# A change to a kernel

A Trainium2 kernel in raw Bass. Each change is traced through the code before it is run; then its result is given, and at the end why.

## The inputs

From the reference program:

~~~python
D_MODEL = 1024
BATCH = 1
SEQ = 1024
DEPTH = 2
DEC_BATCH = 8
DEC_SEQ = 8
PAST_LEN = 1024
PAGE_SIZE = 128
N_A_LAYERS = DEPTH // 2
N_B_LAYERS = DEPTH - N_A_LAYERS
N_HEADS = 16
HEAD_DIM = D_MODEL // N_HEADS
CONV_WIDTH = 3
D_FF = -(-8 * D_MODEL // (3 * 256)) * 256
PLE_DIM = 256
Q_BLOCK = 128
EPS = 1e-6
FORGET_BIAS_INIT = 3.0
kernel_name = "yoco_shortconv_forgetting_attn_step"
_drawn_inputs = setup_inputs
def setup_inputs(seed: int = 0) -> dict:
    key = jax.random.key(seed)
    ks = jax.random.split(key, 28)
    n_pages = PAST_LEN // PAGE_SIZE
    n_used = DEC_BATCH * n_pages
    n_pool = n_used + n_used // 4
    def nrm(k, shape, scale):
        return jax.random.normal(k, shape, jnp.float32) * scale
    return {
        'x_prompt': nrm(ks[0], (BATCH, SEQ, D_MODEL), 1.0),
        'x_sample': nrm(ks[1], (DEC_BATCH, DEC_SEQ, D_MODEL), 1.0),
        'state_conv': nrm(ks[2], (N_A_LAYERS, DEC_BATCH, CONV_WIDTH - 1, D_MODEL), 1.0),
        'cache_k': nrm(ks[3], (n_pool, PAGE_SIZE, N_HEADS, HEAD_DIM), 1.0),
        'cache_v': nrm(ks[4], (n_pool, PAGE_SIZE, N_HEADS, HEAD_DIM), 1.0),
        'cache_logf': jax.nn.log_sigmoid(FORGET_BIAS_INIT + nrm(ks[5], (n_pool, PAGE_SIZE, N_HEADS), 1.0)),
        'page_table': jax.random.permutation(ks[6], n_pool)[:n_used].reshape(DEC_BATCH, n_pages).astype(jnp.int32),
        'p_prompt': nrm(ks[7], (DEPTH, BATCH, SEQ, PLE_DIM), 1.0),
        'p_sample': nrm(ks[8], (DEPTH, DEC_BATCH, DEC_SEQ, PLE_DIM), 1.0),
        'norm_g': 1.0 + nrm(ks[9], (DEPTH, 4, D_MODEL), 0.02),
        'w_in': nrm(ks[10], (N_A_LAYERS, D_MODEL, 3 * D_MODEL), D_MODEL ** -0.5),
        'w_conv': nrm(ks[11], (N_A_LAYERS, CONV_WIDTH, D_MODEL), CONV_WIDTH ** -0.5),
        'w_out': nrm(ks[12], (N_A_LAYERS, D_MODEL, D_MODEL), D_MODEL ** -0.5),
        'g_kv': 1.0 + nrm(ks[13], (D_MODEL,), 0.02),
        'w_k': nrm(ks[14], (D_MODEL, D_MODEL), D_MODEL ** -0.5),
        'w_v': nrm(ks[15], (D_MODEL, D_MODEL), D_MODEL ** -0.5),
        'w_f': nrm(ks[16], (D_MODEL, N_HEADS), D_MODEL ** -0.5),
        'b_f': FORGET_BIAS_INIT + nrm(ks[17], (N_HEADS,), 0.1),
        'w_q': nrm(ks[18], (N_B_LAYERS, D_MODEL, D_MODEL), D_MODEL ** -0.5),
        'w_o': nrm(ks[19], (N_B_LAYERS, D_MODEL, D_MODEL), D_MODEL ** -0.5),
        'w_gate': nrm(ks[20], (DEPTH, D_MODEL, D_FF), D_MODEL ** -0.5),
        'w_up': nrm(ks[21], (DEPTH, D_MODEL, D_FF), D_MODEL ** -0.5),
        'w_down': nrm(ks[22], (DEPTH, D_FF, D_MODEL), D_FF ** -0.5),
        'w_ple': nrm(ks[23], (DEPTH, PLE_DIM, D_MODEL), PLE_DIM ** -0.5),
        'w_ple_gate': nrm(ks[24], (DEPTH, D_MODEL, D_MODEL), D_MODEL ** -0.5),
    }
def setup_inputs(seed=0):
    import zlib
    import numpy as np
    out = dict(_drawn_inputs(seed))
    spreads = {}
    factors = {'g_kv': 2.74}
    for name, (base, spread) in spreads.items():
        noise = np.random.default_rng([zlib.crc32(name.encode()), seed]).standard_normal(out[name].shape)
        drawn = base * np.exp(spread * noise) if base else spread * noise
        out[name] = __import__('jax').numpy.asarray(drawn.astype(out[name].dtype))
    for name, factor in factors.items():
        out[name] = (out[name] * factor).astype(out[name].dtype)
    return out
~~~

## The kernel

This version passes the check below. Parts that the changes do not touch are left out, as marked.

~~~python
from contextlib import ExitStack
import concourse.bass as bass
from concourse import mybir
F32 = mybir.dt.float32
F32R = mybir.dt.float32r
I32 = mybir.dt.int32
ALU = mybir.AluOpType
ACT = mybir.ActivationFunctionType
AX_X = mybir.AxisListType.X
ds = bass.ds
P = 128
D = 1024
C = D // P
SEQ = 1024
NB, NQ = 8, 8
NS = NB * NQ
T = SEQ + NS
H, DH = 16, 64
D_FF = 2816
PLE = 256
PAGE, NPG, POOL = 128, 8, 80
EPS = 1e-6
SCALE = DH ** -0.5
MASKED = -1e30
TILES = [(0, 384), (384, 384), (768, T - 768)]
NT = len(TILES)
# ... lines 27 to 33 stand in the diff
for _name, _ns, _nb in STAGES:
    SLAB0[_name], BLK0[_name] = _s, _b
    _s, _b = _s + _ns, _b + _nb
SLABS, BLKS = _s, _b
RAWS = 3
HLS = 2
ACCS = 2 * NT
# ... lines 41 to 45 left out
ROW_G, ROW_KV, ROW_CONV, ROW_STATE, NVEC = 0, 8, 9, 12, 28
REG = C * T * 4
B0 = 16640
A_H, A_XH, A_XL, A_Y, A_G = (B0 + i * REG for i in range(5))
A_RAW = B0 + 5 * REG
A_WH = A_RAW + RAWS * 4096
A_STG = A_WH + HLS * 4096
A_RB = A_STG + 8192
A_MISC = A_RB + 4352
def trunk(nc, ins, outs):
# ... lines 56 to 60 left out
    kT_dram = nc.dram_tensor("kT_scratch", [D, T], F32).ap()
    fsum_dram = nc.dram_tensor("fsum_scratch", [2, H, SEQ], F32R).ap()
    def sb(name, shape, dt, off):
        return nc.alloc_sbuf_tensor_at(name, shape, dt, offset=off)
    h = sb("h", [P, C, T], F32, A_H)
    xs_hi = sb("xs_hi", [P, C, T], F32R, A_XH)
# ... lines 67 to 73 stand in the diff
    w_lo = [sb(f"w_lo{i}", [P, 1024], F32R, A_RAW + 4096 * i) for i in range(RAWS)]
    bgate = sb("bgate", [P, C, T], F32, A_Y)
    mix_hi = sb("mix_hi", [P, C, T], F32R, A_Y)
    zconv = sb("zconv", [P, C, T], F32, A_G)
    mix_lo = sb("mix_lo", [P, C, T], F32R, A_G)
    NPAD = SEQ + 2
    cup = sb("cup", [P, NPAD + NB * (NQ + 2)], F32, A_STG)
# ... lines 81 to 85 left out
    rbB = sb("rbB", [P, T], F32, A_RB)
# ... lines 87 to 103 left out
    rows_out = [sb(f"rows_out{i}", [P, D], F32, A_STG + 4096 * i) for i in range(2)]
    off = A_MISC
    def misc(name, shape, dt=F32):
        nonlocal off
        n = 4
        for s in shape[1:]:
            n *= s
        t = sb(name, shape, dt, off)
        off += (n + 31) // 32 * 32
        assert off <= 229344
        return t
    vecT = misc("vecT", [P, C, NVEC])
    ident = misc("ident", [P, P])
    ones = misc("ones", [P, 1])
    eps_c = misc("eps_c", [P, 1])
    tok_dev = misc("tok_dev", [P, TOKS * NT])
    tok_inv = misc("tok_inv", [P, TOKS * NT])
    warm = misc("warm", [P, 5])
# ... lines 122 to 127 stand in the diff
    ident_r = sb("ident_r", [P, P], F32R, off + 1024)
    wf_raw = misc("wf_raw", [P, C, H])
    wf_hi = misc("wf_hi", [P, C, H], F32R)
    wf_lo = misc("wf_lo", [P, C, H], F32R)
    lf = misc("lf", [P, NTB, H])
    bf = misc("bf", [H, 1])
    ptab = misc("ptab", [1, NB * NPG], I32)
    segm = misc("segm", [H, NS])
    one16 = misc("one16", [H, 1])
    fsum_new = misc("fsum_new", [H, NS])
# ... lines 138 to 145 stand in the diff
    q_high = [sb(f"q_high{i}", [DH + 4, SEQ], F32R, A_XH + 16384 * i + 12288) for i in range(2)]
# ... lines 147 to 177 stand in the diff
    SSUM = {"n_ffn0": ssum, "n_kv": ssum_kv, "n_ffn1": ssum}
    PSQ = {"n_ffn0": psq, "n_kv": psq_kv, "n_ffn1": psq}
    with ExitStack() as ctx:
        psum = ctx.enter_context(nc.psum_tensor("psum", [P, 8, 512], F32))
        def sem(name):
            return ctx.enter_context(nc.semaphore(name))
        def acc(b, t):
            return psum[:, 3 * (b % 2) + t, 0:TILES[t][1]]
        raw_landed = [sem(f"raw_landed{i}") for i in range(RAWS)]
        hi_ready = sem("hi_ready")
        lo_ready = sem("lo_ready")
        slab_used = sem("slab_used")
        acc_ready = sem("acc_ready")
        acc_free = sem("acc_free")
# ... lines 192 to 196 left out
        tr_act, tr_dve = sem("tr_act"), sem("tr_dve")
        rows_stored = [sem(f"rows_stored{i}") for i in range(2)]
# ... lines 199 to 229 left out
        kT_stored = sem("kT_stored")
        wf_landed, wf_hi_s, wf_lo_s = sem("wf_landed"), sem("wf_hi_s"), sem("wf_lo_s")
        f_acc, f_z = sem("f_acc"), sem("f_z")
        f_act, f_step = sem("f_act"), sem("f_step")
        f_stored = sem("f_stored")
# ... lines 235 to 240 stand in the diff
        aug_landed = [sem(f"aug_landed{i}") for i in range(2)]
        low_split = sem("low_split")
        s_ready, s_max, exp_done = sem("s_ready"), sem("s_max"), sem("exp_done")
        pt_ready, pt_act, pt_dve = sem("pt_ready"), sem("pt_act"), sem("pt_dve")
        pv_done, rinv_s, o_taken = sem("pv_done"), sem("rinv_s"), sem("o_taken")
# ... lines 246 to 248 left out
        kpage_landed = [sem(f"kpage_landed{i}") for i in range(NPG)]
        vpage_landed = [sem(f"vpage_landed{i}") for i in range(NPG)]
# ... lines 251 to 261 left out
        TR_X, TR_K, TR_V = 0, NTB, 2 * NTB
        ROWS0 = {TR_K: 0, TR_V: NTB - 8}
        QBS = (7, 6, 1, 0, 5, 4, 3, 2)
        NI = len(QBS)
# ... lines 266 to 275 left out
        S_AT = (0, 2, 4, 0, 1, 3, 0, 2)
# ... lines 277 to 284 left out
            return [(g, 0, nb)] if nb <= 4 else [(g, 0, 4), (g + 1, 4, nb - 4)]
        def groups_through(i):
# ... lines 287 to 292 stand in the diff
            if isinstance(b, int) and b == 0:
                return 13, 7, 6
# ... lines 295 to 327 left out
        def _(sp):
            def cols(w, c0, n=P, k=C):
                return w[:, ds(c0, n)].rearrange("(k p) n -> p k n", p=P)
            def load(n, src, k, width, i=None, per=0):
                slot = n % RAWS
                if n in (SLAB0["ffn0"] + 1, SLAB0["ffn1"] + 1) and i is None:
                    sp.wait_ge(acc_ready, ready(BLK0["out" if n < SLAB0["o"] else "o"] + 6, 2, True))
                elif i is not None:
                    sp.wait_ge(slab_used, i * per + n)
                elif n >= RAWS:
                    sp.wait_ge(slab_used, n)
                sp.dma_start(raw[slot][:, :].rearrange("p (k n) -> p k n", k=k), src)\
                    .then_inc(raw_landed[slot], 16)
            def plain(name, w, skip=0, take=C):
                for m in range(skip, take):
                    load(SLAB0[name] + m, cols(w, m * P), C, P)
# ... lines 344 to 368 left out
            def ple(layer):
                rows = w_ple[layer].rearrange("(k p) n -> p k n", p=P)
                for u in range(2):
                    load(SLAB0[f"pp{layer}"] + u, rows[:, :, u * 512:(u + 1) * 512], 2, 512)
                plain(f"pg{layer}", w_ple_gate[layer])
            ffn("ffn0", 0)
# ... lines 375 to 385 stand in the diff
                sp.dma_start(kpage[pg][:, :], k_pages[ds(page, 1)].rearrange("o t d -> (o t) d"))\
# ... lines 387 to 398 stand in the diff
                    sp.wait_ge(rows_stored[1], 16 * 5)
                if g >= 4:
                    for q in range((g - 4) * 6, min((g - 3) * 6, NB * NPG)):
                        page = sp.value_load(ptab[0:1, q:q + 1], min_val=0, max_val=POOL - 1)
                        sp.dma_start(lf_page[:, q, :], cache_logf[ds(page, 1)].rearrange("o t h -> (o t) h"))\
                            .then_inc(lfpage_landed, 16)
            sp.wait_ge(pv_done, NPAIRS)
            for pg in range(4, NPG):
                load_k(0, pg)
            with sp.Fori(1, NB) as b:
                for pg in range(NPG):
                    sp.wait_ge(kpage_used, b * NPG + (pg + 1 - NPG))
# ... lines 411 to 421 left out
        def _(pool):
# ... lines 423 to 425 left out
            for tb, (t0, n) in enumerate(TOKB):
                dst = x_nat[:, tb, :] if tb < 8 else xs_nat[:, :]
# ... lines 428 to 468 left out
            def store_rows(tr0, prompt, sample):
                for tb, (t0, n) in enumerate(TOKB):
                    pool.wait_ge(tr_act, tr0 + tb + 1)
                    pool.wait_ge(tr_dve, tr0 + tb + 1)
                    dst = prompt[t0:t0 + n, :] if tb < 8 else sample
                    r = ROWS0[tr0] + tb
                    pool.dma_start(dst, rows_out[r % 2][0:n, :]).then_inc(rows_stored[r % 2], 16)
            pool.wait_ge(acc_free, ACCS + NT * (BLK0["k"] + 8))
            pool.dma_start(kT_dram.rearrange("(c p) t -> p c t", p=P), y[:, :, :]).then_inc(kT_stored, 16)
            pool.wait_ge(f_step, 2)
            pool.dma_start(logf_prompt[0].rearrange("(b p) h -> p b h", p=P), lf[:, 0:8, :])\
                .then_inc(f_stored, 16)
            pool.dma_start(logf_sample.rearrange("b t h -> (b t) h"), lf[P - NS:P, 8, :]).then_inc(f_stored, 16)
# ... lines 482 to 485 left out
            mask(causal[:, :], [[-1, P]], 0, 1)
            pool.wait_ge(f_step, 7)
# ... lines 488 to 494 stand in the diff
                queries = qo[DH * hh:DH * hh + DH, mm, 0:SEQ]
                if g > 1:
                    pool.wait_ge(s_ready, NI * (g - 1))
                for half in range(2):
                    part = slice(DH * half, DH * half + DH)
                    pool.dma_start(k_hh[hh][part, :], keys).then_inc(head_landed[hh], 16)
                    pool.dma_start(q_hl[hh][part, :], queries).then_inc(head_landed[hh], 16)
                pool.dma_start(q_high[hh][0:DH, :], queries).then_inc(head_landed[hh], 16)
            def load_rows(g):
                for t, r in ((k_low, DH), (q_high, DH + 2)):
                    pool.dma_start(t[g % 2][r:r + 2, :], fsum_dram[:, g, :]).then_inc(aug_landed[g % 2], 16)
            def low_parts(g):
# ... lines 507 to 516 stand in the diff
                t0, n = TOKB[tb]
                pool.wait_ge(tr_act, TR_V + tb + 1)
                pool.wait_ge(tr_dve, TR_V + tb + 1)
                if tb < 8:
                    pool.dma_start(v_prompt[0, t0:t0 + n].rearrange("t h d -> t (h d)"), v_keys[:, tb, :])\
                        .then_inc(v_stored, 16)
                else:
                    pool.dma_start(v_sample.rearrange("b t h d -> (b t) (h d)"), rows_out[NTB % 2][0:n, :])\
                        .then_inc(rows_stored[NTB % 2], 16)
            load_head(0)
            pool.wait_ge(consts, 6)
            pool.wait_ge(fs_stored, 32)
# ... lines 529 to 534 stand in the diff
            low_parts(1)
            store_v(8)
            v_pages = cache_v.rearrange("n t h d -> n t (h d)")
            def load_v(b):
                for pg in range(NPG):
                    pool.wait_ge(spv_done, b * (NPG + 1) + (pg + 1))
                    page = pool.value_load(ptab[0:1, ds(b * NPG + pg, 1)], min_val=0, max_val=POOL - 1)
# ... lines 542 to 546 left out
            pool.memset(nexpand[:, :], 0.0).then_inc(consts, 1)
# ... lines 548 to 592 left out
        def _(act_e):
            A = nc.scalar.activation
            def hi(n, gain=None, i=None, per=0, multiplied=None):
                out, src = w_hi[n % HLS], raw[n % RAWS]
                if i is None:
                    act_e.wait_ge(raw_landed[n % RAWS], n // RAWS * 16 + 16)
                    if multiplied is None:
                        act_e.wait_ge(slab_used, n + 1)
                    else:
                        act_e.wait_ge(acc_ready, multiplied)
                else:
                    act_e.wait_ge(raw_landed[n % RAWS], i * (per // RAWS * 16) + (n // RAWS * 16 + 16))
                    act_e.wait_ge(slab_used, i * per + (n + 1))
                if gain is None:
                    A(out[:, :], src[:, :], ACT.Copy).then_inc(hi_ready, 1)
                else:
                    for c in range(C):
# ... lines 610 to 615 stand in the diff
            def block_squares(name, src, m, done, count):
                act_e.wait_ge(done, count)
                if m >= 3:
                    act_e.wait_ge(psq_added, PSQ0[name][1] + m - 2)
                dst = SSUM[name] if m == 0 else PSQ[name][m % 2]
                A(dst[:, :], src[:, m, :], ACT.Square).then_inc(psq_ready, 1)
# ... lines 622 to 628 left out
            def joint(name, y_, squares, post_row, pre_row, ffn_slab):
                b, n0, b0 = JOINT[name], SLAB0[name], BLK0[name]
                def take(m, t):
# ... lines 632 to 635 left out
                    dst = ssum if m == 0 else squares[m % 2]
# ... lines 637 to 639 left out
                def high(t, half):
                    t0, n = TILES[t]
                    act_e.wait_ge(h_dve, 6 * b + 2 * t + half + 1)
                    for c in range(4 * half, 4 * half + 4):
                        ins = A(xs_hi[:, c, t0:t0 + n], h[:, c, t0:t0 + n], ACT.Copy,
                                scale=vecT[:, c, pre_row:pre_row + 1])
# ... lines 646 to 719 left out
            def x_squares(t):
# ... lines 721 to 729 left out
                A(x_dev[:, 3 * t:3 * t + 3], x_sum[:, 3 * t:3 * t + 3], ACT.Sqrt, bias=eps_c[:, :], scale=1.0 / D)\
                    .then_inc(x_std, 1)
            def x_row_kept(t):
                t0, n = TILES[t]
                act_e.wait_ge(x_row, t + 1)
                A(rbB[:, t0:t0 + n], psum[:, 6 + t % 2, 0:n], ACT.Copy).then_inc(x_kept, 1)
            def row(tr0, tb, bank=None):
# ... lines 737 to 745 stand in the diff
            act_e.wait_ge(consts, 3)
            A(warm[:, 4:5], eps_c[:, :], ACT.Sqrt)
            for tb in range(3):
# ... lines 749 to 752 left out
            A(vecT[:, :, :].rearrange("p c n -> p (c n)"), psum[:, 6, 0:C * NVEC], ACT.Copy).then_inc(vec_done, 1)
# ... lines 754 to 778 left out
            def ffn(layer):
# ... lines 780 to 812 left out
                def last_gained(t):
                    t0, nn = TILES[t]
                    act_e.wait_ge(last_squared, NT * layer + t + 1)
                    A(y[:, C - 1, t0:t0 + nn], y[:, C - 1, t0:t0 + nn], ACT.Copy,
                      scale=vecT[:, C - 1, post_row:post_row + 1]).then_inc(y_gained, 1)
# ... lines 818 to 941 left out
            hi_run(SLAB0["k"] + 3, 5, ROW_KV)
            hi_run(SLAB0["q"], 1, ROW_G + 4)
            act_e.wait_ge(f_z, NT + 1)
            A(flog[:, :], fz[:, :], ACT.Abs).then_inc(f_act, 1)
            act_e.wait_ge(f_act, 1)
            A(flog[:, :], flog[:, :], ACT.Exp, scale=-1.0).then_inc(f_act, 1)
# ... lines 948 to 973 stand in the diff
                    act_e.wait_ge(pt_ready, groups_through(i - 2))
                A(prob[i % 2][:, 0:(QBS[i % NI] + 1) * P], s_view(i), ACT.Exp, bias=nmx[:, i % 4:i % 4 + 1],
                  accum_out=rsum[:, i % 16:i % 16 + 1]).then_inc(exp_done, 1)
            def take_probT(i):
                for g, kb, nb in groups(i):
                    if g % 2 == 0:
# ... lines 980 to 982 left out
                        A(probT[i % 4][:, kb:kb + nb, :], psum[:, 5, 0:nb * P].rearrange("p (c t) -> p c t", c=nb),
                          ACT.Copy).then_inc(pt_act, 1)
# ... lines 985 to 1015 left out
            def out_back(b):
                act_e.wait_ge(so_tr, b + 1)
                cols = ds(b * NQ + SEQ, NQ)
# ... lines 1019 to 1057 left out
        def _(dve):
# ... lines 1059 to 1061 left out
            def lo(n, gain=None, i=None, per=0):
                part_hi, part = w_hi[n % HLS], raw[n % RAWS]
                out = w_lo[n % RAWS]
                dve.wait_ge(hi_ready, n + 1 if i is None else i * per + (n + 1))
                if gain is None:
                    V.tensor_tensor(out[:, :], part[:, :], part_hi[:, :].bitcast(F32), ALU.subtract).then_inc(lo_ready, 1)
                else:
                    for c in range(C):
                        k = slice(c * P, (c + 1) * P)
# ... lines 1071 to 1076 stand in the diff
            def tile_ready(blk, t, last=False, two=False, second=0):
                dve.wait_ge(acc_ready, ready(blk, t, two, second))
                if last:
                    dve.sem_inc(slab_used, 1)
# ... lines 1081 to 1087 left out
            dve.sem_inc(acc_free, ACCS)
# ... lines 1089 to 1095 left out
            def x_low(t):
                t0, n = TILES[t]
                dve.wait_ge(tr_dve, 3 * t + 3)
                dve.wait_ge(xs_hi_ready, XS0["in"] + t + 1)
                for c in range(C):
                    ins = V.scalar_tensor_tensor(xs_lo[:, c, t0:t0 + n], h[:, c, t0:t0 + n], vecT[:, c, ROW_G:ROW_G + 1],
                                                 xs_hi[:, c, t0:t0 + n].bitcast(F32), ALU.mult, ALU.subtract)
                ins.then_inc(xs_ready, 1)
            def x_inverse(t):
                dve.wait_ge(x_std, t + 1)
                V.reciprocal(x_inv[:, 3 * t:3 * t + 3], x_dev[:, 3 * t:3 * t + 3]).then_inc(x_ready, 1)
            def row(tr0, tb, bank=None):
# ... lines 1108 to 1116 stand in the diff
            V.memset(x_sum[:, :], 0.0).then_inc(x_zero, 1)
            for tb in range(6):
                take_in(tb)
# ... lines 1120 to 1122 left out
            for tb in range(6, NTB):
# ... lines 1124 to 1131 left out
            with dve.Fori(0, C // 2) as i:
                for u in range(2):
                    m = i * 2 + u
                    mm = ds(m, 1)
# ... lines 1136 to 1140 left out
                    def after(k):
# ... lines 1142 to 1188 left out
                    dve.sem_inc(conv_step, 1)
                    after(CONV_STEPS - 1)
                    dve.sem_inc(conv_step, 1)
                    dve.wait_ge(z_hi, i * 2 + (u + 1))
                    V.tensor_tensor(f(mix_lo[:, mm, :]), f(zconv[:, mm, :]), f(mix_hi[:, mm, :]).bitcast(F32), ALU.subtract)\
                        .then_inc(mix_ready, 1)
            def plain(name, dst, gain_next, scale=None, gain=None, squares=None, after=None, skip=0,
                      scale_of=None):
                n0, b0 = SLAB0[name], BLK0[name]
                for m in range(C):
                    if m < skip or scale_of and m == skip:
# ... lines 1200 to 1206 stand in the diff
                            if t == 1:
                                lo_run(n0 + skip + 1, 1, gain)
                            scale_of(t)
                        tile_ready(b0 + m, t, t == NT - 1 and not (scale_of and m == 0))
                        if scale is None:
                            V.tensor_copy(dst[:, m, t0:t0 + n], acc(b0 + m, t)).then_inc(acc_free, 1)
                        else:
                            V.scalar_tensor_tensor(dst[:, m, t0:t0 + n], acc(b0 + m, t), scale, rbB[:, t0:t0 + n],
                                                   ALU.mult, ALU.mult).then_inc(acc_free, 1)
                    if squares and m > 1:
                        add_squares(squares, m - 1)
                    if after:
                        after(m)
                if squares:
                    add_squares(squares, C - 1)
# ... lines 1222 to 1525 left out
            for t, (t0, n) in enumerate(TILES):
                dve.wait_ge(f_acc, t + 1)
                V.tensor_tensor(fz[:, t0:t0 + n], psum[0:H, 6 + t % 2, 0:n], rbB[0:H, t0:t0 + n], ALU.mult).then_inc(f_z, 1)
            dve.wait_ge(f_z, NT)
            V.tensor_scalar(fz[:, :], fz[:, :], bf[:, 0:1], None, ALU.add).then_inc(f_z, 1)
            dve.wait_ge(f_act, 3)
            V.scalar_tensor_tensor(flog[:, :], fz[:, :], 0.0, flog[:, :], ALU.min, ALU.subtract)\
                .then_inc(f_step, 1)
            def key_row(m):
                if m == 0:
                    dve.wait_ge(f_tr, 1)
# ... lines 1537 to 1571 stand in the diff
            def take_probT(i):
                for g, kb, nb in groups(i):
                    if g % 2:
# ... lines 1575 to 1579 left out
            def inverse(g):
                dve.wait_ge(exp_done, NI * (g + 1))
                c = NI * (g % 2)
                V.reciprocal(rinv[:, c:c + NI, 0], rsum[:, c:c + NI]).then_inc(rinv_s, 1)
# ... lines 1584 to 1609 left out
            def queries(b, par):
                cols = ds(b * NQ + SEQ, NQ)
# ... lines 1612 to 1635 left out
            def out_back(b):
                dve.wait_ge(so_tr, b + 1)
                cols = ds(b * NQ + SEQ, NQ)
# ... lines 1639 to 1696 left out
        def _(pe):
            M = nc.tensor.matmul
# ... lines 1699 to 1702 left out
            def slab(n, i=None, per=0):
                pe.wait_ge(lo_ready, n + 1 if i is None else i * per + (n + 1))
            def weights(n, k):
                return w_hi[n % HLS][:, k], w_lo[n % RAWS][:, k]
            def tile_in_parts(blocks, xh, xl, xs0, t):
                t0, n = TILES[t]
                pe.wait_ge(xs_hi_ready, xs0 + t + 1)
                for out, sl in blocks:
                    for c in range(C):
                        wh, wl = weights(sl, slice(c * P, (c + 1) * P))
# ... lines 1713 to 1738 left out
            def transposes_in(tr0, src_of):
                for tb, (t0, n) in enumerate(TOKB):
                    g = tr0 + tb
                    if g >= 3:
                        pe.wait_ge(tr_act, g - 2)
                        pe.wait_ge(tr_dve, g - 2)
                    for half in range(2):
                        for c in range(4):
                            ins = src_of(tb, t0, n, half, c, 2 * (g % 3) + half)
                        ins.then_inc(tr_ready, 1)
# ... lines 1749 to 1829 left out
            def plain(name, xh, xl, xs0=None, after=None, start=0, stop=C, after_tile=None):
                for m in range(start, stop):
                    slab(SLAB0[name] + m)
                    block8(BLK0[name] + m, m, SLAB0[name] + m, xh, xl, xs0, after_tile)
                    if after:
                        after(m)
# ... lines 1836 to 1948 left out
            def ffn(layer):
# ... lines 1950 to 1987 left out
                def down(n, blk, chunks, par, last=False):
                    pe.wait_ge(hid_ready, chunks * NT + NT)
                    for s in range(2):
                        slab(n + s)
                        for m in range(4):
                            for t, (t0, nn) in enumerate(TILES):
                                pe.wait_ge(acc_free, blk * NT + ((4 * s + m) * NT + t + 1))
                                for c in range(2):
                                    wh, wl = weights(n + s, slice(c * 512 + m * P, c * 512 + (m + 1) * P))
# ... lines 1997 to 2006 left out
            def ple(layer):
                n0, b0 = SLAB0[f"pg{layer}"], BLK0[f"pg{layer}"]
                q = TOKS * layer + 2 * NT
                def embedded(m, t):
                    (t0, n), g = TILES[t], emb_item(layer, m, t)
                    pe.wait_ge(acc_free, g + 1)
                    for c in range(2):
                        wh, wl = weights(n0 - 2 + m // 4, slice(c * 512 + (m % 4) * P, c * 512 + (m % 4 + 1) * P))
# ... lines 2015 to 2039 left out
                for m in range(1, C):
                    slab(n0 + m)
                    for t, (t0, n) in enumerate(TILES):
                        g = gate_item(layer, m, t)
                        pe.wait_ge(acc_free, g + 1)
                        for c in range(C):
                            wh, wl = weights(n0 + m, slice(c * P, (c + 1) * P))
# ... lines 2047 to 2085 left out
            def out_of(src):
                def go(tb, t0, n, half, c, bank):
                    return nc.tensor.transpose(psum[0:n, bank, c * P:(c + 1) * P], src[:, 4 * half + c, t0:t0 + n],
                                               ident[:, :])
                return go
            def key_row(tb):
                g, (t0, n) = TR_K + tb, TOKB[tb]
                if tb == 0:
                    pe.wait_ge(f_step, 1)
# ... lines 2095 to 2097 left out
                    ins.then_inc(f_tr, 1)
                    pe.wait_ge(f_step, 2)
                pe.wait_ge(tr_act, g)
                pe.wait_ge(tr_dve, g)
                for half in range(2):
                    for c in range(4):
                        ins = out_of(y)(tb, t0, n, half, c, 6 + half)
                    ins.then_inc(tr_ready, 1)
# ... lines 2106 to 2117 stand in the diff
                    ins = nc.tensor.transpose(psum[0:H, 6 + tb // 4, (tb % 4) * P:(tb % 4 + 1) * P], lf[:, tb, :],
# ... lines 2119 to 2129 stand in the diff
                g, qb = i // NI, QBS[i % NI]
                hh, b = g % 2, S_AT[i % NI]
                if i % NI == 0:
                    pe.wait_ge(aug_landed[hh], 32 * (g // 2 + 1))
# ... lines 2134 to 2172 left out
            def spread(g):
                pe.wait_ge(rinv_s, g + 1)
                pe.wait_ge(pt_act, HEADG // 2 * (g + 1) + (1 if g < H - 1 else 0))
                for k in range(0, NI, 2):
                    for u in range(2):
                        qb = QBS[k + u]
# ... lines 2179 to 2186 stand in the diff
                transpose_probs(i)
                if i % 2 == 0 and i:
# ... lines 2189 to 2193 left out
            pe.sem_inc(st_ready, 3)
            pe.sem_inc(spv_done, NPG + 1)
# ... lines 2196 to 2335 left out
    arrays, ins, outs = {}, [], []
# ... lines 2337 to 2345 left out
~~~

## The check

Each version is built for the chip and then run in the instruction-level simulator with its race detector on. The run must end, and the outputs must be finite and agree with the reference within bounds. A version can fail by a data race, a semaphore race, a deadlock, NaN or inf, wrong values, a read of memory that it has not written, or a refusal by the build. The simulator fills memory that was never written with NaN and refuses most reads of bytes that still belong to an earlier tile.

## Change 1, to the kernel above

~~~diff
--- before.py
+++ after.py
@@ -27,7 +27,7 @@
 TOKB = [(128 * i, 128) for i in range(8)] + [(SEQ, NS)]
 NTB = len(TOKB)
 STAGES = [("in", 24, 24), ("out", 8, 8), ("ffn0", 66, 132), ("pp0", 2, 8), ("pg0", 8, 8),
-          ("k", 8, 8), ("q", 8, 8), ("v", 8, 8), ("o", 8, 8), ("ffn1", 66, 132), ("pp1", 2, 8),
+          ("k", 8, 8), ("q", 8, 8), ("v", 24, 6), ("o", 8, 8), ("ffn1", 66, 132), ("pp1", 2, 8),
           ("pg1", 8, 8)]
 SLAB0, BLK0 = {}, {}
 _s = _b = 0
@@ -67,7 +67,6 @@
     xs_lo = sb("xs_lo", [P, C, T], F32R, A_XL)
     y_mix = sb("y_mix", [P, C, T], F32, A_XH)
     y = sb("y", [P, C, T], F32, A_Y)
-    vT = sb("vT", [P, C, T], F32, A_Y)
     qo = sb("qo", [P, C, T], F32, A_G)
     raw = [sb(f"raw{i}", [P, 1024], F32, A_RAW + 4096 * i) for i in range(RAWS)]
     w_hi = [sb(f"w_hi{i}", [P, 1024], F32R, A_WH + 4096 * i) for i in range(HLS)]
@@ -122,6 +121,7 @@
     x_sum = misc("x_sum", [P, NTB])
     x_dev = misc("x_dev", [P, NTB])
     x_inv = misc("x_inv", [P, NTB])
+    v_inv = misc("v_inv", [P, NTB])
     convT = misc("convT", [P, C, 2 + 2 * NB])
     causal = sb("causal", [P, P], F32, off)
     causal_r = sb("causal_r", [P, P], F32R, off + 512)
@@ -138,8 +138,9 @@
     conv_rows = sb("conv_rows", [2 + 2 * NB, D], F32, A_STG)
     fz = sb("fz", [H, T], F32, A_G + 6 * T * 4)
     flog = sb("flog", [H, T], F32, A_G + 7 * T * 4)
-    k_raw = sb("k_raw", [P, SEQ], F32, A_RAW + 4096)
-    q_raw = sb("q_raw", [P, SEQ], F32, A_WH + 4096)
+    raw_first = sb("raw_first", [P, SEQ], F32, A_XL + 4736)
+    raw_next = sb("raw_next", [P, SEQ], F32, A_RAW)
+    aug = sb("aug", [P, SEQ], F32, A_RB)
     k_hh = [sb(f"k_hh{i}", [P, SEQ], F32R, A_XH + 16384 * i) for i in range(2)]
     k_low = [sb(f"k_low{i}", [DH + 4, SEQ], F32R, A_XH + 16384 * i + 4096) for i in range(2)]
     q_hl = [sb(f"q_hl{i}", [P, SEQ], F32R, A_XH + 16384 * i + 8192) for i in range(2)]
@@ -147,31 +148,31 @@
     fsum = sb("fsum", [H, SEQ], F32, A_STG)
     fsum_hi = sb("fsum_hi", [H, SEQ], F32R, A_STG + 4096)
     fsum_lo = sb("fsum_lo", [H, SEQ], F32R, A_STG)
-    prob = [sb(f"prob{i}", [P, SEQ], F32, A_Y + 4736 + 4096 * i) for i in range(2)]
+    prob = [sb(f"prob{i}", [P, SEQ], F32, A_XL + 4736 + 4096 * i) for i in range(2)]
     probT = [sb(f"probT{i}", [P, 8, P], F32, off) for i, off in
-             enumerate((A_Y, A_Y + 12928, A_Y + 17024, A_Y + 29792))]
-    v_keys = sb("v_keys", [P, 8, D], F32, A_XL)
-    nmx = sb("nmx", [P, 8], F32, A_Y + 4608)
-    rsum = sb("rsum", [P, 2 * 8], F32, A_Y + 4096)
-    rinv = sb("rinv", [P, 2 * 8, 1], F32, A_Y + 4160)
-    rinv_row = sb("rinv_row", [P, 512], F32, A_XL + 32768)
+             enumerate((A_XL, A_XL + 12928, A_XL + 17024, A_XL + 29792))]
+    v_keys = sb("v_keys", [P, 8, D], F32, A_Y)
+    nmx = sb("nmx", [P, 8], F32, A_XL + 4608)
+    rsum = sb("rsum", [P, 2 * 8], F32, A_XL + 4096)
+    rinv = sb("rinv", [P, 2 * 8, 1], F32, A_XL + 4160)
+    rinv_row = sb("rinv_row", [P, 512], F32, A_Y + 32768)
     NK = NPG * PAGE
     kT = [sb(f"kT{i}", [P, C, 512], F32, A_XH + 16384 * i) for i in range(2)]
-    v_page = sb("v_page", [P, NPG, D], F32, A_XL)
-    sprob = sb("sprob", [P, NK + NS], F32, A_Y)
+    v_page = sb("v_page", [P, NPG, D], F32, A_Y)
+    sprob = sb("sprob", [P, NK + NS], F32, A_XL)
     o_rows = sb("o_rows", [P, 2 * P], F32, A_STG + 2560)
-    sstat = sb("sstat", [P, 8], F32, A_Y + 4704)
+    sstat = sb("sstat", [P, 8], F32, A_XL + 4704)
     kpage = [sb(f"kpage{i}", [P, D], F32, off) for i, off in
-             enumerate([A_RAW, A_RAW + 8192, A_WH, A_RB] + [A_Y + 4736 + 4096 * i for i in range(4)])]
-    k_newT = sb("k_newT", [P, C, NS], F32, A_Y + 21120)
+             enumerate([A_RAW + 4096, A_RAW + 8192, A_WH, A_RB] + [A_XL + 4736 + 4096 * i for i in range(4)])]
+    k_newT = sb("k_newT", [P, C, NS], F32, A_XL + 21120)
     lf_page = sb("lf_page", [P, NB * NPG, H], F32, A_STG + 4096)
-    nexpand = sb("nexpand", [H, P], F32, A_Y + 23680)
-    qsel = sb("qsel", [NQ, P], F32, A_Y + 24192)
-    wmask = sb("wmask", [NQ, 120], F32, A_Y + 24704)
-    cum_new = [sb(f"cum_new{i}", [H, NS], F32, A_Y + 25184 + 256 * i) for i in range(2)]
-    v_new = sb("v_new", [NS, D], F32, A_Y + 25696)
-    sprobT = sb("sprobT", [P, NPG + 1, P], F32, A_Y + 29792)
-    cum = sb("cum", [H, NK], F32, A_RAW + 4096)
+    nexpand = sb("nexpand", [H, P], F32, A_XL + 23680)
+    qsel = sb("qsel", [NQ, P], F32, A_XL + 24192)
+    wmask = sb("wmask", [NQ, 120], F32, A_XL + 24704)
+    cum_new = [sb(f"cum_new{i}", [H, NS], F32, A_XL + 25184 + 256 * i) for i in range(2)]
+    v_new = sb("v_new", [NS, D], F32, A_XL + 25696)
+    sprobT = sb("sprobT", [P, NPG + 1, P], F32, A_XL + 29792)
+    cum = sb("cum", [H, NK], F32, A_RAW)
     lf_pageT = sb("lf_pageT", [H, NK], F32, A_WH + 4096)
     QW = 32
     qdiag = [sb(f"qdiag{i}", [P, C, QW], F32, A_STG + 512 + 1024 * i) for i in range(2)]
@@ -235,6 +236,7 @@
         f_tr = sem("f_tr")
         fs_stored = sem("fs_stored")
         v_stored = sem("v_stored")
+        v_col, v_col_kept = sem("v_col"), sem("v_col_kept")
         aug_one, mask_ready = sem("aug_one"), sem("mask_ready")
         head_landed = [sem(f"head_landed{i}") for i in range(2)]
         head_raw_landed = sem("head_raw_landed")
@@ -287,6 +289,16 @@
             return groups(i)[-1][0] + 1
         def o_view(u, qb):
             return psum[DH * u:DH * u + DH, 7, P * (qb // 2):P * (qb // 2) + P]
+        V_PASSES, V_UNITS = 3, 6
+        V0 = SLAB0["v"]
+        V_END = NT * (BLK0["v"] + 6)
+        def v_unit_ready(tb, half):
+            return NT * BLK0["v"] + 2 * tb + half + 1
+        def v_slab_used(s):
+            return HLS + V0 + s + 1
+        V_FIRST_CHUNKS = 2 * C + 4
+        def head_raw(g):
+            return raw_next if g else raw_first
         def ready(blk, t, two=False, second=0):
             return blk * NT + (2 * t + second + 1 if two else second * NT + t + 1)
         def st_before(b):
@@ -375,11 +387,12 @@
             ple(0)
             plain("k", w_k)
             plain("q", w_q[0])
-            plain("v", w_v)
+            for k in range(V_PASSES * C):
+                load(V0 + k, w_v[(k % C) * P:(k % C + 1) * P, :].rearrange("p (o n) -> p o n", o=1), 1, D)
             sp.dma_start(ptab[:, :], page_table.rearrange("(o b) n -> o (b n)", o=1)).then_inc(tab_landed, 16)
             sp.wait_ge(tab_landed, 16)
-            sp.wait_ge(acc_ready, NT * (BLK0["v"] + 8))
             sp.wait_ge(kT_stored, 16)
+            sp.wait_ge(slab_used, v_slab_used(V_FIRST_CHUNKS - 1))
             k_pages = cache_k.rearrange("n t h d -> n t (h d)")
             def load_k(b, pg):
                 page = sp.value_load(ptab[0:1, ds(b * NPG + pg, 1)], min_val=0, max_val=POOL - 1)
@@ -387,12 +400,14 @@
                     .then_inc(kpage_landed[pg], 16)
             for g in range(H):
                 hh, mm = g % 2, g // 2
-                if g:
+                if g == 1:
+                    sp.wait_ge(acc_ready, V_END)
+                elif g:
                     sp.wait_ge(low_split, 2 * g)
-                sp.dma_start(k_raw[0:DH, :], kT_dram[DH * g:DH * g + DH, 0:SEQ]).then_inc(head_raw_landed, 16)
-                sp.dma_start(q_raw[DH:P, :], qo[DH * hh:DH * hh + DH, mm, 0:SEQ]).then_inc(head_raw_landed, 16)
+                sp.dma_start(head_raw(g)[0:DH, :], kT_dram[DH * g:DH * g + DH, 0:SEQ]).then_inc(head_raw_landed, 16)
+                sp.dma_start(head_raw(g)[DH:P, :], qo[DH * hh:DH * hh + DH, mm, 0:SEQ]).then_inc(head_raw_landed, 16)
                 if g == 2:
-                    sp.wait_ge(acc_free, ACCS + NT * (BLK0["v"] + 8))
+                    sp.wait_ge(acc_free, ACCS + V_END)
                     for pg in range(4):
                         load_k(0, pg)
                 if g == 4:
@@ -488,7 +503,7 @@
             pool.dma_start(fsum_dram[0], fsum_hi[:, :]).then_inc(fs_stored, 16)
             pool.dma_start(fsum_dram[1], fsum_lo[:, :]).then_inc(fs_stored, 16)
             pool.wait_ge(kT_stored, 16)
-            pool.wait_ge(acc_ready, NT * (BLK0["v"] + 8))
+            pool.wait_ge(slab_used, v_slab_used(V_FIRST_CHUNKS - 1))
             def load_head(g):
                 hh, mm = g % 2, g // 2
                 keys = kT_dram[DH * g:DH * g + DH, 0:SEQ]
@@ -507,10 +522,10 @@
                 hh = g % 2
                 pool.wait_ge(head_raw_landed, 32 * (g + 1))
                 pool.wait_ge(head_landed[hh], 80 * (g // 2 + 1))
-                nc.gpsimd.tensor_tensor(k_low[hh][0:DH, :], k_raw[0:DH, :], k_hh[hh][0:DH, :].bitcast(F32), ALU.subtract)\
+                nc.gpsimd.tensor_tensor(k_low[hh][0:DH, :], head_raw(g)[0:DH, :], k_hh[hh][0:DH, :].bitcast(F32), ALU.subtract)\
                     .then_inc(low_split, 1)
                 pool.wait_ge(low_split, 2 * g + 1)
-                nc.gpsimd.tensor_tensor(q_hl[hh][DH:P, :], q_raw[DH:P, :], q_hl[hh][DH:P, :].bitcast(F32), ALU.subtract)\
+                nc.gpsimd.tensor_tensor(q_hl[hh][DH:P, :], head_raw(g)[DH:P, :], q_hl[hh][DH:P, :].bitcast(F32), ALU.subtract)\
                     .then_inc(low_split, 1)
                 pool.wait_ge(low_split, 2 * g + 2)
             def store_v(tb):
@@ -529,6 +544,7 @@
             pool.wait_ge(aug_one, 3)
             load_rows(0)
             low_parts(0)
+            pool.wait_ge(acc_ready, V_END)
             load_head(1)
             pool.wait_ge(aug_one, 5)
             load_rows(1)
@@ -610,6 +626,12 @@
                         ins = A(out[:, c * P:(c + 1) * P], src[:, c * P:(c + 1) * P], ACT.Copy,
                                 scale=vecT[:, c, gain:gain + 1])
                     ins.then_inc(hi_ready, 1)
+            def hi_v(s):
+                n = V0 + s
+                act_e.wait_ge(raw_landed[n % RAWS], n // RAWS * 16 + 16)
+                act_e.wait_ge(slab_used, n + 1)
+                A(w_hi[n % HLS][:, :], raw[n % RAWS][:, :], ACT.Copy, scale=vecT[:, s % C, ROW_KV:ROW_KV + 1])\
+                    .then_inc(hi_ready, 1)
             def hi_run(n, count, gain=None):
                 for j in range(n, n + count):
                     hi(j, gain)
@@ -737,9 +759,6 @@
                 g, r, n = tr0 + tb, ROWS0[tr0] + tb, TOKB[tb][1]
                 bank = 2 * (g % 3) if bank is None else bank
                 act_e.wait_ge(tr_ready, 2 * g + 1)
-                if tr0 == TR_V and tb < 8:
-                    A(v_keys[:, tb, 0:512], psum[:, bank, :], ACT.Copy).then_inc(tr_act, 1)
-                    return
                 if r >= 2:
                     act_e.wait_ge(rows_stored[r % 2], 16 * (r // 2))
                 A(rows_out[r % 2][0:n, 0:512], psum[0:n, bank, :], ACT.Copy).then_inc(tr_act, 1)
@@ -948,26 +967,51 @@
             act_e.wait_ge(f_act, 2)
             A(flog[:, :], flog[:, :], ACT.Ln, bias=ones[0:H, :]).then_inc(f_act, 1)
             for m in range(C):
-                hi_run(SLAB0["q"] + m + 1, 1, ROW_G + 4 if m < C - 1 else ROW_KV)
+                if m < C - 1:
+                    hi_run(SLAB0["q"] + m + 1, 1, ROW_G + 4)
+                else:
+                    hi_v(0)
                 row(TR_K, m, 6)
             row(TR_K, 8, 6)
-            hi_run(SLAB0["v"] + 1, 3, ROW_KV)
+            for s in range(1, 4):
+                hi_v(s)
             act_e.wait_ge(f_step, 6)
             act_e.wait_ge(rows_stored[1], 16 * 4)
             A(fsum_hi[:, :], fsum[:, :], ACT.Copy).then_inc(f_act, 1)
-            hi_run(SLAB0["v"] + 4, 4, ROW_KV)
-            act_e.wait_ge(acc_free, ACCS + NT * (BLK0["v"] + 8))
-            act_e.wait_ge(aug_one, 1)
-            for hh in range(2):
-                A(k_low[hh][DH:DH + 4, :], k_raw[DH:DH + 4, :], ACT.Copy).then_inc(aug_one, 1)
-                A(q_high[hh][DH:DH + 4, :], k_raw[DH:DH + 4, :], ACT.Copy, scale=-1.0).then_inc(aug_one, 1)
+            for s in range(4, 7):
+                hi_v(s)
+            act_e.wait_ge(v_col, 1)
+            A(v_inv[:, :], psum[:, 7, 0:NTB], ACT.Copy).then_inc(v_col_kept, 1)
             act_e.wait_ge(consts, 6)
             A(causal_r[:, :], causal[:, :], ACT.Copy).then_inc(mask_ready, 1)
             A(ident_r[:, :], ident[:, :], ACT.Copy).then_inc(mask_ready, 1)
-            for tb in range(NTB):
-                if tb == 8:
+            hi_v(7)
+            hi_v(8)
+            def aug_rows(hh):
+                A(k_low[hh][DH:DH + 4, :], aug[DH:DH + 4, :], ACT.Copy).then_inc(aug_one, 1)
+                A(q_high[hh][DH:DH + 4, :], aug[DH:DH + 4, :], ACT.Copy, scale=-1.0).then_inc(aug_one, 1)
+            def value_row(tb):
+                n, k = TOKB[tb][1], 2 * tb % V_UNITS
+                act_e.wait_ge(acc_ready, v_unit_ready(tb, 0))
+                if tb < 8:
+                    dst = v_keys[:, tb, 0:512]
+                else:
                     act_e.wait_ge(fs_stored, 32)
-                row(TR_V, tb)
+                    act_e.wait_ge(rows_stored[1], 16 * 4)
+                    dst = rows_out[1][0:n, 0:512]
+                A(dst, psum[0:n, k, :], ACT.Copy, scale=v_inv[0:n, tb:tb + 1]).then_inc(tr_act, 1)
+            act_e.wait_ge(kT_stored, 16)
+            act_e.wait_ge(v_col_kept, 1)
+            for p in range(V_PASSES):
+                for tb in range(3 * p, 3 * p + 3):
+                    value_row(tb)
+                for s in range(C * p + C + 1, min(C * p + 2 * C + 1, V_PASSES * C)):
+                    hi_v(s)
+                    if s == V_FIRST_CHUNKS + 1:
+                        act_e.wait_ge(aug_one, 1)
+                        aug_rows(0)
+            act_e.wait_ge(acc_ready, V_END)
+            aug_rows(1)
             def exps(i):
                 act_e.wait_ge(s_max, i + 1)
                 if i >= 2:
@@ -1071,6 +1115,11 @@
                         ins = V.scalar_tensor_tensor(out[:, k], part[:, k], vecT[:, c, gain:gain + 1],
                                                      part_hi[:, k].bitcast(F32), ALU.mult, ALU.subtract)
                     ins.then_inc(lo_ready, 1)
+            def lo_v(s):
+                n = V0 + s
+                dve.wait_ge(hi_ready, n + 1)
+                V.scalar_tensor_tensor(w_lo[n % RAWS][:, :], raw[n % RAWS][:, :], vecT[:, s % C, ROW_KV:ROW_KV + 1],
+                                       w_hi[n % HLS][:, :].bitcast(F32), ALU.mult, ALU.subtract).then_inc(lo_ready, 1)
             def lo_run(n, count, gain=None):
                 for j in range(n, n + count):
                     lo(j, gain)
@@ -1108,9 +1157,6 @@
                 g, r, n = tr0 + tb, ROWS0[tr0] + tb, TOKB[tb][1]
                 bank = 2 * (g % 3) + 1 if bank is None else bank
                 dve.wait_ge(tr_ready, 2 * g + 2)
-                if tr0 == TR_V and tb < 8:
-                    V.tensor_copy(v_keys[:, tb, 512:D], psum[:, bank, :]).then_inc(tr_dve, 1)
-                    return
                 if r >= 2:
                     dve.wait_ge(rows_stored[r % 2], 16 * (r // 2))
                 V.tensor_copy(rows_out[r % 2][0:n, 512:D], psum[0:n, bank, :]).then_inc(tr_dve, 1)
@@ -1200,7 +1246,9 @@
                         pass
                     elif m < C - 1:
                         lo_run(n0 + m + 1, 1, gain)
-                    elif gain_next != "none":
+                    elif gain_next == "v":
+                        lo_v(0)
+                    else:
                         lo_run(n0 + m + 1, 1, gain_next)
                     for t, (t0, n) in enumerate(TILES):
                         if scale_of and m == 0:
@@ -1537,35 +1585,54 @@
                     V.tensor_copy(lf[:, :, :], psum[:, 6, 0:NTB * H].rearrange("p (b n) -> p b n", b=NTB))\
                         .then_inc(f_step, 1)
                 row(TR_K, m, 7)
-            plain("q", qo, ROW_KV, scale=SCALE, gain=ROW_G + 4, after=key_row)
+            plain("q", qo, "v", scale=SCALE, gain=ROW_G + 4, after=key_row)
             row(TR_K, 8, 7)
             V.memset(segm[:, :], 1.0).then_inc(f_step, 1)
             V.memset(one16[:, :], 1.0).then_inc(f_step, 1)
             dve.wait_ge(f_step, 4)
             V.memset(segm[:, :].rearrange("p (b t) -> p b t", b=NB)[:, :, 0:1], 0.0).then_inc(f_step, 1)
             dve.wait_ge(kT_stored, 16)
-            def forget_sums(m):
-                if m == 1:
-                    dve.wait_ge(f_tr, 3)
-                    dve.wait_ge(f_step, 5)
-                    dve.wait_ge(rows_stored[0], 16 * 5)
-                    V.tensor_tensor_scan(fsum[:, :], one16[:, :].broadcast_to([H, SEQ]),
-                                         psum[0:H, 6:8, :].rearrange("p a b -> p (a b)"), 0.0,
-                                         ALU.mult, ALU.add).then_inc(f_step, 1)
-                elif m == 4:
-                    dve.wait_ge(f_act, 4)
-                    V.tensor_tensor(fsum_lo[:, :], fsum[:, :], fsum_hi[:, :].bitcast(F32), ALU.subtract)\
-                        .then_inc(f_step, 1)
-                    dve.wait_ge(f_tr, 4)
-                    V.tensor_tensor_scan(fsum_new[:, :], segm[:, :], psum[0:H, 6, P - NS:P], 0.0, ALU.mult, ALU.add)\
-                        .then_inc(f_step, 1)
-                elif m == 6:
-                    V.memset(k_raw[DH:DH + 4, :], 1.0).then_inc(aug_one, 1)
-            plain("v", vT, "none", scale=1.0, gain=ROW_KV, after=forget_sums)
-            for tb in range(NTB):
-                if tb == 8:
+            lo_v(1)
+            lo_v(2)
+            dve.wait_ge(f_tr, 3)
+            dve.wait_ge(f_step, 5)
+            dve.wait_ge(rows_stored[0], 16 * 5)
+            V.tensor_tensor_scan(fsum[:, :], one16[:, :].broadcast_to([H, SEQ]),
+                                 psum[0:H, 6:8, :].rearrange("p a b -> p (a b)"), 0.0,
+                                 ALU.mult, ALU.add).then_inc(f_step, 1)
+            for s in range(3, 6):
+                lo_v(s)
+            dve.wait_ge(f_act, 4)
+            V.tensor_tensor(fsum_lo[:, :], fsum[:, :], fsum_hi[:, :].bitcast(F32), ALU.subtract).then_inc(f_step, 1)
+            dve.wait_ge(f_tr, 4)
+            V.tensor_tensor_scan(fsum_new[:, :], segm[:, :], psum[0:H, 6, P - NS:P], 0.0, ALU.mult, ALU.add)\
+                .then_inc(f_step, 1)
+            lo_v(6)
+            dve.wait_ge(v_col, 1)
+            V.memset(aug[DH:DH + 4, :], 1.0).then_inc(aug_one, 1)
+            lo_v(7)
+            lo_v(8)
+            def value_row(tb):
+                n, k = TOKB[tb][1], 2 * tb % V_UNITS + 1
+                dve.wait_ge(acc_ready, v_unit_ready(tb, 1))
+                if tb % 3 == 2:
+                    dve.sem_inc(slab_used, 1)
+                if tb < 8:
+                    dst = v_keys[:, tb, 512:D]
+                else:
                     dve.wait_ge(fs_stored, 32)
-                row(TR_V, tb)
+                    dve.wait_ge(rows_stored[1], 16 * 4)
+                    dst = rows_out[1][0:n, 512:D]
+                V.tensor_scalar(dst, psum[0:n, k, :], v_inv[0:n, tb:tb + 1], None, ALU.mult).then_inc(tr_dve, 1)
+            dve.wait_ge(v_col_kept, 1)
+            for p in range(V_PASSES):
+                for tb in range(3 * p, 3 * p + 3):
+                    value_row(tb)
+                for s in range(C * p + C + 1, min(C * p + 2 * C + 1, V_PASSES * C)):
+                    lo_v(s)
+            dve.wait_ge(tr_act, TR_V + NTB)
+            dve.wait_ge(tr_dve, TR_V + NTB)
+            dve.sem_inc(acc_free, V_PASSES * V_UNITS)
             def maxes(i):
                 dve.wait_ge(s_ready, i + 1)
                 V.reduce_max(nmx[:, i % 4:i % 4 + 1], s_view(i), AX_X, negate=True).then_inc(s_max, 1)
@@ -2106,12 +2173,7 @@
             pe.wait_ge(acc_free, ACCS + NT * (BLK0["k"] + 8))
             plain("q", xs_hi, xs_lo, after=key_row)
             key_row(8)
-            def forget_rows(m):
-                if m == 3:
-                    pe.wait_ge(f_step, 6)
-                    nc.tensor.transpose(psum[0:H, 6, 0:P], lf[:, 8, :], ident[:, :]).then_inc(f_tr, 1)
-                if m:
-                    return
+            def forget_rows():
                 pe.wait_ge(tr_act, TR_V)
                 pe.wait_ge(tr_dve, TR_V)
                 for tb in range(8):
@@ -2119,11 +2181,39 @@
                                               ident[:, :])
                     if tb % 4 == 3:
                         ins.then_inc(f_tr, 1)
-            plain("v", xs_hi, xs_lo, after=forget_rows)
-            pe.wait_ge(acc_free, ACCS + NT * (BLK0["v"] + 8))
-            transposes_in(TR_V, out_of(vT))
-            pe.wait_ge(tr_act, TR_V + NTB)
-            pe.wait_ge(tr_dve, TR_V + NTB)
+            def inverse_columns():
+                pe.wait_ge(f_step, 6)
+                nc.tensor.transpose(psum[0:H, 6, 0:P], lf[:, 8, :], ident[:, :]).then_inc(f_tr, 1)
+                for tb in range(NTB):
+                    t0, n = TOKB[tb]
+                    ins = M(psum[0:n, 7, tb:tb + 1], rbB[0:1, t0:t0 + n], ones[0:1, 0:1], start=True, stop=True)
+                ins.then_inc(v_col, 1)
+            for p in range(V_PASSES):
+                for c in range(C):
+                    s = C * p + c
+                    slab(V0 + s)
+                    wh, wl = w_hi[(V0 + s) % HLS], w_lo[(V0 + s) % RAWS]
+                    for tb in range(3 * p, 3 * p + 3):
+                        t0, n = TOKB[tb]
+                        xh, xl = xs_hi[:, c, t0:t0 + n], xs_lo[:, c, t0:t0 + n]
+                        for half in range(2):
+                            k = 2 * (tb - 3 * p) + half
+                            cols = slice(512 * half, 512 * half + 512)
+                            if c == 0 and p == 0:
+                                pe.wait_ge(acc_free, NT * BLK0["v"] + k + 1)
+                            elif c == 0:
+                                pe.wait_ge((tr_act, tr_dve)[half], TR_V + tb - 2)
+                            M(psum[0:n, k, :], xh, wh[:, cols], start=c == 0, stop=False)
+                            M(psum[0:n, k, :], xh, wl[:, cols], start=False, stop=False)
+                            ins = M(psum[0:n, k, :], xl, wh[:, cols], start=False, stop=c == C - 1)
+                            if c == C - 1:
+                                ins.then_inc(acc_ready, 1)
+                    if c < C - 1:
+                        ins.then_inc(slab_used, 1)
+                    if s == 0:
+                        forget_rows()
+                    elif s == 4:
+                        inverse_columns()
             pe.wait_ge(mask_ready, 2)
             pe.wait_ge(f_step, 8)
             def scores(i):
@@ -2179,8 +2269,14 @@
                         ins = M(psum[DH * u:DH * u + DH, 5, P * (qb // 2):P * (qb // 2) + P],
                                 rinv[:, NI * (g % 2) + k + u, :].broadcast_to([P, DH]), ident[:, :], start=True, stop=True)
                 ins.then_inc(rinv_spread, 1)
+            pe.wait_ge(tr_act, TR_V + NTB - 2)
+            pe.wait_ge(tr_dve, TR_V + NTB - 2)
             scores(0)
+            pe.wait_ge(tr_act, TR_V + NTB - 1)
+            pe.wait_ge(tr_dve, TR_V + NTB - 1)
             scores(1)
+            pe.wait_ge(tr_act, TR_V + NTB)
+            pe.wait_ge(tr_dve, TR_V + NTB)
             for i in range(NITEMS):
                 if i + 2 < NITEMS:
                     scores(i + 2)
~~~

### Trace

1. Hunks in order.
- STAGES: "v" becomes 24 slabs and 6 blocks.
- vT goes; `v_inv` joins misc.
- k_raw/q_raw become `raw_first` (A_XL+4736) and `raw_next` (A_RAW); `aug` lies on rbB.
- prob, probT, statistics and sprob move to A_XL; v_keys and v_page move to A_Y; kpage[0] and cum swap slots.
- New semaphores `v_col`, `v_col_kept`; new helper numbers.
- SP: 24 row loads, a wait on chunk 19, and a new wait at g == 1.
- Pool: the same chunk wait; V_END before `load_head(1)`.
- ACT and DVE: `hi_v`/`lo_v`, `value_row`, `aug_rows`.
- PE: token-major v products in banks 0-5, `inverse_columns` in bank 7, split waits before scores.

2. Space. A_MISC = 16640+5·34816+12288+8192+8192+4352 = 223744. Misc apart from the two tok tiles: 896+512+32+32+32+4·64+576+3·512+576+32+256+256+32+256 = 5280 bytes, giving 229024. That leaves 320 under the asserted 229344, so each tok tile may take 160 bytes (TOKS up to 13). TOKS is in an omitted line; the `TOKS * layer + 2 * NT` indexing suggests 9, which needs 128 each. The assert is then met, though by little.

3. Counts. V0 = 24+8+66+2+8+8+8 = 124. Three passes of 6 units give 18 acc_ready increments, which equals NT·6. `v_unit_ready(tb, half)` follows PE's tb-major order, and `sem_inc(acc_free, 18)` restores that count after both tr waits. The slab count is HLS+n+1 after slab n, so `hi_v(s)` waiting on V0+s+1 means slab s-2 was used. That is the double buffer.

4. Do PE and DVE both raising slab_used collide? PE raises it for c = 0..6, DVE for c = 7 at `tb % 3 == 2`. PE's next increment, chunk 8, comes after unit 5 waited for tr_dve ≥ TR_V+3, which follows DVE's sem_inc. In pass 0, unit 5 waits for acc_free NT·BLK0+6, after q's last sem_inc. One chain, so no collision.

5. Deadlock? ACT runs hi_v(1..3), waits f_step 6, runs hi_v(4..6), then waits v_col. DVE runs lo_v(1), lo_v(2), scans (f_step 6, with f_tr 3 raised after PE's chunk 0), then lo_v(3..5). hi_v(5) needs chunk 3, which needs lo_v(3). PE raises f_tr 4 and v_col after chunk 4. hi_v(8) needs chunk 6 and lo_v(6), and DVE reaches that. In the loops, hi_v(9) needs DVE's increment inside value_row(2); p=1 covers s = 17..23 and p=2 none. The consts increments ahead of `act_e.wait_ge(consts, 6)` are omitted. No cycle in the printed lines.

6. Banks and operands. Each unit owns one bank, cleared at c == 0 by start. A later pass waits `(tr_act, tr_dve)[half]` ≥ TR_V+tb-2, the evacuation of tb-3. `inverse_columns` waits f_step 6, so the scan has left banks 6 and 7. Its K = 1 product of the rbB row and 1.0 gives per-token columns. Column 8 fills only 64 rows; the other rows hold key-row transposes and `v_inv[0:n]` never uses them. Scale pointers are [n,1] fp32 and legal. The scores waits match banks 0-1, 2-3 and 4.

7. Overlays. Is xs still live when head 0 arrives? After chunk 19, pass 2 still reads c = 4..7, from byte 17408 on. k_hh[0] to q_high[0] end at 16384 and raw_first at 8832 of A_XL. `load_head(1)` comes after V_END. aug_rows(0) follows hi_v(21), whose wait V0+22 is that same chunk. v_keys over y: ACT and DVE wait kT_stored, and PE's key transposes precede `acc_ready`. The memset of aug touches partitions 64-67 after v_col, while PE read partition 0. kpage[3] over aug waits low_split 4, which lies behind aug_one 5 on pool.

8. head_raw_landed. Formerly every g ≥ 1 waited `sp.wait_ge(low_split, 2 * g)`, so g = 1's copies were issued only after pool had passed `pool.wait_ge(head_raw_landed, 32 * (g + 1))` for g = 0. Now g == 1 waits only `acc_ready, V_END`. The data side is covered, since raw_first and raw_next are different memory. Is the semaphore side covered?

9. SP issues two copies for g = 0, 16 each, after chunk 19. It then waits for V_END and issues two more, 16 each, on the same semaphore. V_END is raised by PE matmuls fed by lo_ready, tr_act and tr_dve. ACT's `aug_rows(0)` waits on aug_one and `hi_v` on raw_landed; DVE's value rows wait on acc_ready. None of these waits on head_raw_landed, low_split or head_landed. So V_END does not imply that g = 0's copies have landed, or that pool has passed its wait for 32.

10. Pool is further delayed before that wait by head_landed, aug_one 3 and `load_rows(0)`, so it may still be standing there when g = 1's copies finish. The Trainium skill's DMA page states that engines finish independently, and that two DMAs in flight sharing one semaphore let a wait pass early because later completions fill the count. Here some of the increments of g = 1's key copy can join those of g = 0's key copy in making 32, and pool would read raw_first[64:128] before the q copy has fully landed. Issue order on SP gives no completion order. From g = 2 the wait is low_split 4, behind low_parts(1), so only this pair is open.

11. Other shared DMA counts. head_landed and aug_landed are per parity; head 2's load waits `s_ready`. aug_one has one ordered producer per stage. The code after attention that reuses A_Y and A_XL is omitted.

12. Weighing. Values, banks and overlays traced clean. The open place is head_raw_landed: wait 32 can be met by increments of g = 0 or g = 1, since the low_split wait at g = 1 was removed. The missing order holds on every schedule, while the stale read behind it needs unlucky timing. The forecast is therefore that the race detector reports a semaphore race on `head_raw_landed`.

Verdict before the run: it fails with a semaphore race (chance of passing: 10 in 100).

### Result

The version failed with a semaphore race.

~~~text
SemaphoreRace: SP (I-481) increments semaphore 202:head_raw_landed from 32 to 48 and is not ordered after Pool (I-1996)'s wait for it >= 32, which can be met by SP (I-478) (incremented it to 16), SP (I-479) (incremented it to 32) and also by SP (I-479) (incremented it to 32) and this update: on hardware the wait may pass after either.
~~~

## Trying a fix

Step 10 found this: I-478 and I-479 are head 0's copies (16, 32), I-481 is head 1's (48), and I-1996 is `low_parts(0)`'s wait. With the one semaphore kept, SP must issue head 1 after both counted increments; waiting for 32 supplies that and keeps `raw_next`'s early load.

~~~diff
--- before.py
+++ after.py
@@ -403,4 +403,5 @@
                 if g == 1:
                     sp.wait_ge(acc_ready, V_END)
+                    sp.wait_ge(head_raw_landed, 32)
                 elif g:
                     sp.wait_ge(low_split, 2 * g)
~~~

Only head 0's two copies can meet the new wait, so head 1's increments come after everything Pool's wait for 32 counts. Head 2 stays behind `low_split` 4. Both copies are already issued when SP waits, so no cycle arises, and no count or space changes. The remaining risk is a hidden fault in the moved overlays, chiefly the decode tiles in `A_XL` and `A_Y`, whose writers are partly left out. Chance of passing: 80 in 100.

The patched version failed with a data race.

~~~text
RaceCondition: Single-core race (core 0)
WRITE(xs_lo_51) without proper synchronization with prior op READ(sstat_160) which is DVE instruction #1793, but this WRITE is only synchronized with DVE instructions through #1791.
Prior Instruction I-8495 : DVE TensorScalarPtr wait:S[spv_done]>=81 out=[dt.float32@o_rows_159_set:[[256, 128], [1, 256]]] in=[dt.float32@psum_set+3584:[[4096, 128], [1, 256]], dt.float32@sstat_160_set+6:[[8, 128], [1, 1]]] op0=AluOpType.mult reverse0=False op1=AluOpType.bypass reverse1=False apply_transpose=False is_tensor_scalar_addr=False is_scalar_tensor_tensor=False is_tensor_tensor_scan=False negate_second_output=False  update:S[so_rows]++1
[cut]
~~~

### A second try, on top of the first

The first fault is gone; the run now reaches a second one that it hid. DVE #1793 (I-8495) waits for `spv_done` 81, scales bank 7 by `sstat` into `o_rows`, and raises `so_rows`. A write of `xs_lo` follows DVE only through #1791. The message is cut before the writer's own line; likely it waits for the last value product, which was enough while `A_XL` held only `v_page`. Change 1 moved `sstat` to `A_XL + 4704`, inside `xs_lo`, although DVE still reads it after that product. A repair needs a later wait, an explicit drain or another home for `sstat`. The wait belongs in left-out lines, and no byte of `A_Y` is unassigned: `v_page` 32768 plus `rinv_row` 2048 is 34816. `v_inv` is spent before attention, and its 36 bytes cover `sstat`'s 32. Tiles consumed by PE products precede `spv_done`.

~~~diff
--- before.py
+++ after.py
@@ -122,4 +122,5 @@
     x_dev = misc("x_dev", [P, NTB])
     x_inv = misc("x_inv", [P, NTB])
+    sstat = sb("sstat", [P, 8], F32, off)
     v_inv = misc("v_inv", [P, NTB])
     convT = misc("convT", [P, C, 2 + 2 * NB])
@@ -162,5 +163,4 @@
     sprob = sb("sprob", [P, NK + NS], F32, A_XL)
     o_rows = sb("o_rows", [P, 2 * P], F32, A_STG + 2560)
-    sstat = sb("sstat", [P, 8], F32, A_XL + 4704)
     kpage = [sb(f"kpage{i}", [P, D], F32, off) for i, off in
              enumerate([A_RAW + 4096, A_RAW + 8192, A_WH, A_RB] + [A_XL + 4736 + 4096 * i for i in range(4)])]
~~~

`sstat` then shares no byte with `xs_lo`, and misc grows by nothing. Both engines' reads of `v_inv` end before PE passes `tr_act` and `tr_dve` at `TR_V + NTB`, and sample scores, which feed `sstat`, come later. The risk is another tile in `A_XL` that ACT, DVE or Pool touches after the last product in a left-out line; the printed ones appear to be consumed by PE before it. Chance of passing: 79 in 100.

The patched version passed the check.

The runs confirm both faults: the semaphore race went with the first edit, the data race with the second. The patch cures both; it was not run on a chip. Head 1's raw copies no longer overlap head 0's; the early load of head 0 stays.

The second try guesses at the writer's wait in left-out lines. Its "`A_XL` held only `v_page`" is false: `v_keys` and `rinv_row` lay there too. Its "`v_inv` is spent before attention" is also too strong: PE issues `scores(0)` behind `TR_V + NTB - 2` and `scores(1)` behind `TR_V + NTB - 1`, so the last value rows may still read `v_inv` then. The bound that it gives later, `TR_V + NTB`, is the one that the move needs.

## Why change 1 failed

The deciding rule: with DMA increments and a `>=` wait, an increment that the wait did not count is safe only when ordered after that wait, or after the increments it counted. In the passing kernel `low_split` 2 gave that order for head 1; `V_END` guards bytes alone. The Trainium skill's DMA page agrees: two DMAs in flight on one semaphore can satisfy a wait before the earlier one has landed. A chip could therefore subtract from stale bytes of `raw_first`, if a head 0 copy outlasts the last value chunks; not run.

The second fault has its own rule: a tile's last reader has to be ordered before a later writer of the same bytes. Before the change `sstat` lay in `A_Y`, outside `xs_lo`. The move placed it inside, while its last read comes after the final value product. A writer ordered only behind that product is not ordered behind the read.

The trace in hindsight. The forecast was right about the first fault, and steps 8 to 10 found it.

One detail of step 10 is false: "delayed before that wait by head_landed". In `low_parts` the `head_raw_landed` wait comes first and the `head_landed` wait follows. What precedes it includes `aug_one` 3 and `load_rows(0)`.

Step 10 pairs the two key copies; the message pairs another two. Either pair makes 32.

Step 12 says "overlays traced clean", which the second run disproves: `sstat` in `A_XL` races with a write of `xs_lo`. Step 1 lists the move of the statistics, and step 11 leaves the reuse after attention open, but no step set the last reader of each moved tile against the next stage's writes.

Step 2 guesses 9 for TOKS, and step 5 relies on left-out `consts` increments; no message speaks of either. The patched version adds nothing to misc's total and keeps the value loops of step 5, so its pass shows that the assert is met and that those waits end in the simulator. It does not show that TOKS is 9.

To carry over. When a second buffer lets a later DMA start before the earlier one is consumed, check the shared completion semaphore as well as the bytes: the replaced wait may have been the only thing that kept the later increments out of the earlier wait. When tiles move to another region, check the last reader of each, small ones included, against the next writer of that region.
